# HGRN2 intra-chunk scores: the two widest decay levels share one PSUM bank, with changes to the PE/DVE handshake and the interleaved projection matmuls

A Trainium2 kernel in raw Bass, reviewed for correctness before it was run.

## The reference

~~~python
import math
import jax, jax.numpy as jnp
from jax import lax
import numpy as np
D_MODEL = 1024
BATCH = 1
SEQ = 2048
DEPTH = 1
D_MIX = D_MODEL
HG_HEADS = 4
HG_DK = 128
HG_DV = 128
HG_WIDTH = HG_HEADS * HG_DV
HG_CHUNK = 64
AT_HEADS = 8
AT_HEAD_DIM = 64
AT_WIDTH = AT_HEADS * AT_HEAD_DIM
DILATED_PATTERNS = ((128, 1), (512, 4), (2048, 16))
ATT_BLOCK = 128
ROPE_THETA = 10000.0
NORM_EPS = 1e-6
IN_SPLITS = (HG_HEADS * HG_DK, HG_HEADS * HG_DK, HG_WIDTH, HG_WIDTH,
             AT_WIDTH, AT_WIDTH, AT_WIDTH, AT_WIDTH)
IN_COLS = sum(IN_SPLITS)
kernel_name = "hgrn2_dilated_attn_parallel_hybrid"
def rms_norm(x, w):
    xf = x.astype(jnp.float32)
    y = xf * lax.rsqrt(jnp.mean(xf * xf, axis=-1, keepdims=True) + NORM_EPS)
    return y * w.astype(jnp.float32)
def rope(x, positions):
    half = x.shape[-1] // 2
    inv_freq = 1.0 / (ROPE_THETA ** (jnp.arange(half, dtype=jnp.float32) / half))
    ang = positions.astype(jnp.float32)[:, None] * inv_freq[None, :]
    cos = jnp.cos(ang)[:, None, :]
    sin = jnp.sin(ang)[:, None, :]
    x1, x2 = x[..., :half], x[..., half:]
    return jnp.concatenate([x1 * cos - x2 * sin, x2 * cos + x1 * sin], axis=-1)
def hgrn2_mixer(q, f_logit, i, lb):
    B, S, H, DK = q.shape
    DV = i.shape[-1]
    C = HG_CHUNK
    nC = S // C
    log_f = jnp.logaddexp(jnp.log(lb), jnp.log1p(-lb) + jax.nn.log_sigmoid(f_logit))
    k = -jnp.expm1(log_f)
    q = jax.nn.silu(q)
    def chunks(t):
        return t.reshape(B, nC, C, H, t.shape[-1]).transpose(1, 0, 3, 2, 4)
    causal = (jnp.arange(C)[:, None] >= jnp.arange(C)[None, :])[:, :, None]
    def step(state, inp):
        qc, kc, vc, gc = inp
        b = jnp.cumsum(gc, axis=2)
        o_inter = jnp.einsum('bhck,bhkv->bhcv', qc * jnp.exp(b), state)
        diff = b[:, :, :, None, :] - b[:, :, None, :, :]
        decay = jnp.exp(jnp.where(causal, diff, -jnp.inf))
        scores = jnp.einsum('bhtk,bhtsk,bhsk->bhts', qc, decay, kc)
        o_intra = jnp.einsum('bhts,bhsv->bhtv', scores, vc)
        b_last = b[:, :, -1:, :]
        k_dec = kc * jnp.exp(b_last - b)
        new_state = jnp.exp(b_last[:, :, 0, :])[..., None] * state + \
            jnp.einsum('bhsk,bhsv->bhkv', k_dec, vc)
        return new_state, o_inter + o_intra
    state0 = jnp.zeros((B, H, DK, DV), jnp.float32)
    _, out = lax.scan(step, state0, (chunks(q), chunks(k), chunks(i), chunks(log_f)))
    return out.transpose(1, 0, 3, 2, 4).reshape(B, S, H, DV)
def dilated_window_attention(q, k, v, window, dilation):
    B, S, H, Dh = q.shape
    span = window // dilation
    assert span <= ATT_BLOCK
    BLK = ATT_BLOCK
    L = S // dilation
    nb = -(-L // BLK)
    Lp = nb * BLK
    def to_sub(t):
        t = t.reshape(B, L, dilation, H, Dh).transpose(0, 2, 3, 1, 4)
        return jnp.pad(t, ((0, 0), (0, 0), (0, 0), (0, Lp - L), (0, 0)))
    def band(t):
        tp = jnp.pad(t, ((0, 0), (0, 0), (0, 0), (BLK, 0), (0, 0)))
        tp = tp.reshape(B, dilation, H, nb + 1, BLK, Dh)
        return jnp.concatenate([tp[:, :, :, :-1], tp[:, :, :, 1:]], axis=-2)
    qb = to_sub(q).reshape(B, dilation, H, nb, BLK, Dh)
    kb = band(to_sub(k))
    vb = band(to_sub(v))
    s = jnp.einsum('bdhnqc,bdhnkc->bdhnqk', qb, kb) * (Dh ** -0.5)
    qi = jnp.arange(BLK)[:, None]
    kj = jnp.arange(2 * BLK)[None, :]
    dist = qi + BLK - kj
    key_idx = jnp.arange(nb)[:, None, None] * BLK + kj[None] - BLK
    valid = (dist >= 0)[None] & (dist <= span)[None] & (key_idx >= 0)
    s = jnp.where(valid, s, -jnp.inf)
    m = jnp.max(s, axis=-1, keepdims=True)
    p = jnp.exp(s - m)
    l = jnp.sum(p, axis=-1, keepdims=True)
    o = jnp.einsum('bdhnqk,bdhnkc->bdhnqc', p, vb) / l
    lse = (m + jnp.log(l))[..., 0]
    o = o.reshape(B, dilation, H, Lp, Dh)[:, :, :, :L].transpose(0, 3, 1, 2, 4).reshape(B, S, H, Dh)
    lse = lse.reshape(B, dilation, H, Lp)[..., :L].transpose(0, 3, 1, 2).reshape(B, S, H)
    return o, lse
def setup_inputs(seed: int = 0) -> dict:
    key = jax.random.key(seed)
    ks = jax.random.split(key, 8)
    x = jax.random.normal(ks[0], (BATCH, SEQ, D_MODEL), jnp.float32)
    norm_w = 1.0 + 0.02 * jax.random.normal(ks[1], (DEPTH, D_MODEL), jnp.float32)
    w_in = jax.random.normal(ks[2], (DEPTH, D_MODEL, IN_COLS), jnp.float32) * D_MODEL ** -0.5
    hgrn_lb_logits = 0.5 * jax.random.normal(ks[3], (DEPTH + 1, HG_HEADS * HG_DK), jnp.float32)
    hg_norm_w = 1.0 + 0.02 * jax.random.normal(ks[4], (DEPTH, HG_HEADS * HG_DV), jnp.float32)
    w_out = jax.random.normal(ks[5], (DEPTH, D_MIX, D_MODEL), jnp.float32) * D_MIX ** -0.5
    final_norm_w = 1.0 + 0.02 * jax.random.normal(ks[6], (D_MODEL,), jnp.float32)
    return {"x": x, "norm_w": norm_w, "w_in": w_in, "hgrn_lb_logits": hgrn_lb_logits,
            "hg_norm_w": hg_norm_w, "w_out": w_out, "final_norm_w": final_norm_w}
def reference(x, norm_w, w_in, hgrn_lb_logits, hg_norm_w, w_out, final_norm_w):
    B, S, _ = x.shape
    positions = jnp.arange(S, dtype=jnp.int32)
    lb_table = jnp.cumsum(jax.nn.softmax(hgrn_lb_logits.astype(jnp.float32), axis=0), axis=0)
    split_points = list(np.cumsum(IN_SPLITS)[:-1])
    h = x
    for layer in range(DEPTH):
        u = rms_norm(h, norm_w[layer])
        proj = jnp.einsum('bsd,dc->bsc', u, w_in[layer].astype(jnp.float32))
        hg_q, hg_f, hg_i, hg_z, at_q, at_k, at_v, at_z = jnp.split(proj, split_points, axis=-1)
        lb = jnp.clip(lb_table[layer], 1e-6, 1.0 - 1e-6).reshape(HG_HEADS, HG_DK)
        o_hg = hgrn2_mixer(hg_q.reshape(B, S, HG_HEADS, HG_DK),
                           hg_f.reshape(B, S, HG_HEADS, HG_DK),
                           hg_i.reshape(B, S, HG_HEADS, HG_DV), lb)
        g = hg_norm_w[layer].astype(jnp.float32).reshape(HG_HEADS, HG_DV)
        o_hg = o_hg * lax.rsqrt(jnp.mean(o_hg * o_hg, axis=-1, keepdims=True) + NORM_EPS) * g
        o_hg = o_hg.reshape(B, S, HG_WIDTH) * jax.nn.silu(hg_z)
        q = rope(at_q.reshape(B, S, AT_HEADS, AT_HEAD_DIM), positions)
        k = rope(at_k.reshape(B, S, AT_HEADS, AT_HEAD_DIM), positions)
        v = at_v.reshape(B, S, AT_HEADS, AT_HEAD_DIM)
        outs, lses = [], []
        for window, dilation in DILATED_PATTERNS:
            o_i, lse_i = dilated_window_attention(q, k, v, window, dilation)
            outs.append(o_i)
            lses.append(lse_i)
        mix_w = jax.nn.softmax(jnp.stack(lses, axis=0), axis=0)[..., None]
        o_at = jnp.sum(mix_w * jnp.stack(outs, axis=0), axis=0)
        o_at = o_at.reshape(B, S, AT_WIDTH) * jax.nn.silu(at_z)
        mixed = jnp.concatenate([o_hg, o_at], axis=-1)
        y = jnp.einsum('bsc,cd->bsd', mixed, w_out[layer].astype(jnp.float32))
        h = h + y.astype(h.dtype)
    return rms_norm(h, final_norm_w).astype(x.dtype)
_drawn_inputs = setup_inputs
def setup_inputs(seed=0):
    import zlib
    import numpy as np
    out = dict(_drawn_inputs(seed))
    spreads = {}
    factors = {'norm_w': 4.613, 'hgrn_lb_logits': 2.71, 'hg_norm_w': 7.514, 'final_norm_w': 2.738}
    for name, (base, spread) in spreads.items():
        noise = np.random.default_rng([zlib.crc32(name.encode()), seed]).standard_normal(out[name].shape)
        drawn = base * np.exp(spread * noise) if base else spread * noise
        out[name] = __import__('jax').numpy.asarray(drawn.astype(out[name].dtype))
    for name, factor in factors.items():
        out[name] = (out[name] * factor).astype(out[name].dtype)
    return out
~~~

## The kernel before

This version passed the check below.

Parts that the change does not touch are left out, as marked.

~~~python
import itertools
from contextlib import ExitStack
import numpy as np
import concourse.bass as bass
from concourse import mybir
F32 = mybir.dt.float32
F32R = mybir.dt.float32r
I32 = mybir.dt.int32
ALU = mybir.AluOpType
ACT = mybir.ActivationFunctionType
P = 128
SEQ, D = 2048, 1024
KT_N = D // P
TILES = SEQ // P
HG_UNITS, AT_UNITS = 4, 4
DENSE = HG_UNITS
AT_BLOCKS = AT_UNITS * 4
AT_TILES = AT_UNITS * 16
HG_PIECES = 4 * (2 * HG_UNITS + 3)
GC = 256
PIECES = 4
X_SLOTS = 4
Q_SLOTS = 3
NEAR_SLOTS = 3
FAR_SLOTS = 6
AT_SLOTS = 3
MX_SLOTS = 4
BLOCKS = 4
BT = SEQ // BLOCKS
CH = BT // P
HD = 64
EPS = 1e-6
PARTS = 8
LEVELS = 5
MASKED = -1e30
ONE = 1
HG_BLOCKS = HG_UNITS * BLOCKS
HG_TILES = ((3, 3, 3, 3), (4, 4, 4, 4), (4, 4, 4, 4), (2, 3, 6, 5))
SPLIT_AT = (1, 4, 7, 10)
def hg_steps():
    steps = [("N", 0, 0), ("G", 0, 0), ("G", 0, 1), ("P", 0, 0)] + [("V", 0, i) for i in range(2)]
    steps += [("G", 0, 2), ("G", 0, 3), ("K", 0, 0), ("L", 0, 0), ("P", 0, 1)]
    steps += [("V", 0, 2), ("V", 0, 3)] + [("T", 0, t) for t in range(4)]
    for n in range(HG_BLOCKS):
        u, b = divmod(n, BLOCKS)
        tile = sum(HG_TILES[u][:b]) + (4 if u == 0 else 0)
        tiles = [("T", u, tile + i) for i in range(HG_TILES[u][b])]
        steps.append(("M", u, b))
        if n + 1 < HG_BLOCKS:
            steps += [("K", *divmod(n + 1, BLOCKS)), ("L", *divmod(n + 1, BLOCKS))]
        if b == 0 and u > 0:
            steps += [("V", u, 2), ("V", u, 3)]
        if n + 2 < HG_BLOCKS:
            steps.append(("P", *divmod(n + 2, BLOCKS)))
        else:
            steps += tiles[:2]
# ... lines 57 to 70 left out
HG_STEPS = hg_steps()
# ... lines 72 to 89 left out
def far_runs(tile):
    runs, kk, many = [], 0, tile // CH % BLOCKS + 1
    while kk < many:
        run = min(many - kk, FAR_SLOTS - far_slot(tile, kk) % FAR_SLOTS)
        runs.append((kk, run))
        kk += run
    return runs
def far_loads(tile):
    return sum(len(far_runs(z)) for z in range(tile % 2, tile + 1, 2))
def build(nc, x, w_groups, w_units, w_out, norm_w, gate_g, lb_logits, final_w, rope, near_mask, far_mask, tri_masks, out):
    vg_dram = nc.dram_tensor("values_gates", (HG_UNITS, SEQ, GC), F32, kind="Internal").ap()
    v_dram = nc.dram_tensor("values", (2, SEQ, GC), F32, kind="Internal").ap()
    mixed_dram = nc.dram_tensor("mixed", (SEQ, D // 2), F32, kind="Internal").ap()
    at_dram = nc.dram_tensor("attended", (D // 2, SEQ), F32, kind="Internal").ap()
    wt_dram = nc.dram_tensor("mix_weights", (AT_BLOCKS, 2, 2, BT), F32, kind="Internal").ap()
    stat_dram = nc.dram_tensor("far_stats", (AT_BLOCKS, BT * 4), F32, kind="Internal").ap()
    with ExitStack() as ctx:
        BASE = 1152
        def at(name, start, shape, dt=F32):
            return nc.alloc_sbuf_tensor_at(name, [P] + list(shape), dt, offset=BASE + 4 * start)
        def sem(name):
            return ctx.enter_context(nc.semaphore(name))
        bank = [ctx.enter_context(nc.psum_tensor(f"bank{i}", [P, 512], F32)) for i in range(8)]
        U_HI, U_LO, W_AT, STAGE, IDENT, SG, VG, ROOM_AT, NW = 0, 16384, 32768, 40960, 41984, 42112, 42368, 42880, 57040
        ROOM = NW - ROOM_AT
# ... lines 115 to 149 left out
        q_in = r.take(BT)
        st = r.take(CH, P)
        k_tok = r.take(CH, P)
        states = [r.take(CH, P) for _ in range(2)]
# ... lines 154 to 196 left out
        w16, _ = take("w16", [2, 2, CH])
        u_raw = at("u_raw", U_LO, [KT_N, SEQ])
        wo_hi = [u_hi[:, :, 512 * s:512 * s + 512] for s in range(2)]
        wo_lo = [u_lo[:, :, 512 * s:512 * s + 512] for s in range(2)]
        wo_raw = [u_raw[:, :, 512 * s:512 * s + 512] for s in range(2)]
        strips = iter([U + SEQ * k + D + 512 * z for U in (U_HI, U_LO) for k in range(KT_N) for z in range(2)])
        def late(name, shape, dt=F32):
            where = [next(strips) for _ in range(int(np.prod(shape)) // 512)]
            assert where[-1] - where[0] < D
            return at(name, where[0], shape, dt)
        mT_hi = [late(f"mT_hi{s}", [KT_N, P], F32R) for s in range(2)]
        mT_lo = [late(f"mT_lo{s}", [KT_N, P], F32R) for s in range(2)]
        xr = [late(f"xr{s}", [D]) for s in range(MX_SLOTS)]
        hh = [late(f"hh{s}", [D]) for s in range(2)]
        hsq, fw = late("hsq", [D]), late("fw", [D])
        at_in = [late(f"at_in{s}", [4, P]) for s in range(AT_SLOTS)]
        mx = [late(f"mx{s}", [D // 2]) for s in range(MX_SLOTS)]
        last_gate = late("last_gate", [BT])
        ms_f, rs_f, o_half = at("ms_f", STAGE, [TILES]), at("rs_f", STAGE + TILES, [TILES]), at("o_half", STAGE + 2 * TILES, [1])
        def gate_of(n):
            return last_gate[:, :] if n == AT_BLOCKS - 1 else gate[:, :]
        def y_bank(t, half):
            return ((bank[0], bank[7]) if t == 0 or t % 2 else (bank[3], bank[6]))[half]
        def turn_bank(t):
            return (bank[0], bank[7])[t] if t < 2 else bank[1 + t % 2]
        const_ready, tri_landed, lb_landed = sem("const_ready"), sem("tri_landed"), sem("lb_landed")
        lb_step, lb_ready, g_landed = sem("lb_step"), sem("lb_ready"), sem("g_landed")
        x_landed0, x_landed1, xsq_done = sem("x_landed0"), sem("x_landed1"), sem("xsq_done")
        rstd_done, xn_done, xT_done = sem("rstd_done"), sem("xn_done"), sem("xT_done")
        un_done, uhi_done, ulo_done = sem("un_done"), sem("uhi_done"), sem("ulo_done")
        w_landed0, w_landed1, hi_done = sem("w_landed0"), sem("w_landed1"), sem("hi_done")
        lo_done, vz_ready, sig_done = sem("lo_done"), sem("vz_ready"), sem("sig_done")
        gate_done, gated, vg_stored0 = sem("gate_done"), sem("gated"), sem("vg_stored0")
        vg_stored1, q_ready, f_ready = sem("vg_stored1"), sem("q_ready"), sem("f_ready")
        sq_done, f_read, q_read = sem("sq_done"), sem("f_read"), sem("q_read")
        fk_ready, lev_ready, lev_mm = sem("fk_ready"), sem("lev_ready"), sem("lev_mm")
        lev_read, kt_mm, kt_read = sem("lev_read"), sem("kt_mm"), sem("kt_read")
        u_mm, st_ready, o_mm = sem("u_mm"), sem("st_ready"), sem("o_mm")
        osq_done, rs_done, out_done0 = sem("osq_done"), sem("rs_done"), sem("out_done0")
        out_done1, vg_loaded0, vg_loaded1 = sem("out_done1"), sem("vg_loaded0"), sem("vg_loaded1")
        out_stored0, out_stored1, cur_ready = sem("out_stored0"), sem("out_stored1"), sem("cur_ready")
        passed_sp, passed_dve, passed_pool = sem("passed_sp"), sem("passed_dve"), sem("passed_pool")
        lb_cur = sem("lb_cur")
# ... lines 240 to 272 left out
        AHEAD = 12
        def fillers(tile, first, many):
            at_ = AHEAD + 6 * tile + first
            return fill[at_:at_ + many]
        def dst_of(piece):
            if piece < HG_PIECES:
# ... lines 279 to 281 left out
            if piece < HG_PIECES + 2:
                kind, half = 2, piece - HG_PIECES
            else:
                kind, half = divmod((piece - HG_PIECES - 2) % 6, 2)
            st_ = stage[piece % 2][:, :, :].rearrange("p a b -> p (a b)").rearrange("p (k c) -> p k c", k=4)
            rows = slice(4 * half, 4 * half + 4)
            if kind == 2:
                return z_hi[:, rows, :], z_lo[:, rows, :], st_
            cols = slice(P * kind, P * kind + P)
            return w_hi[1][:, rows, cols], w_lo[1][:, rows, cols], st_
        def gather_keys(queue, n, heads=(0, 1)):
            cols = slice((n % BLOCKS) * BT, (n % BLOCKS + 1) * BT)
            for h in heads:
                for z in range(2):
                    queue.dma_start(ks[h][64 * z:64 * z + 64, cols].bitcast(F32),
                                    turned[z][64 + 32 * h:96 + 32 * h, :, :].bitcast(F32)).then_inc(ks_landed[h], 16)
        def first_raw(i):
            return stage[i][:, :, :] if i < 2 else w_raw[:, 2 * (i - 2):2 * (i - 2) + 2, :]
        def vz_bank(t, beside):
            if beside == "queries":
                return bank[0]
            return {"prologue": (bank[7], bank[0]), "hgrn": (bank[7], bank[5]), "dense": (bank[1], bank[2])}[beside][t % 2]
        def value_bank(u, t):
            return "queries" if u == HG_UNITS - 1 and t >= 5 and t % 2 else "hgrn"
        def unit_pieces(v):
            first = HG_PIECES + 2 + 6 * (v - 1)
            return range(first, first + 6)
        ctx.enter_context(nc.allow_non_contiguous_dma(reason="strips of 512 bytes and more"))
        block = ctx.enter_context(nc.Block())
        @block.sync
        def _(sp):
# ... lines 313 to 410 left out
            def gather_queries(n, h):
                for z in range(2):
                    src = turned[z][32 * h:32 * h + 32, :, :].bitcast(F32).rearrange("p a b -> p (a b)")
                    sp.dma_start(qd[(2 * n + h) % Q_SLOTS][64 * z:64 * z + 64, :, :].bitcast(F32).rearrange("p a b -> p (a b)"),
                                 src[:, None, :].to_broadcast([32, 2, 2 * BT])).then_inc(qd_landed[h], 16)
            load_piece(2 * DENSE + 2, 2)
            load_piece(2 * DENSE + 2, 3)
# ... lines 418 to 424 left out
            for t in range(TILES):
                phase1_store(DENSE + 1, t, True)
                if t == 5:
                    after(qk_lo, 1)
# ... lines 429 to 448 left out
            def widen_weights(n):
                after(wt_stored, 16 * (n + 1))
                after(b_read, min(n + 3, AT_BLOCKS))
                for h in range(2):
                    sp.dma_start(wide[HD * h:HD * h + HD, :, :], wt_dram[n, :, h, :][None, :, :].to_broadcast([HD, 2, BT]))\
# ... lines 454 to 541 left out
        def _(pe):
            def split_matmuls(dst, lhs_hi, lhs_lo, rhs_hi, rhs_lo, done, pieces=None):
                for k in range(KT_N):
# ... lines 545 to 551 left out
                    yield last
            def run(matmuls):
                for _ in matmuls:
                    pass
            def phase1_tile(U, t, beside):
                if t >= 2:
                    pe.wait_ge(sig_done, U * 16 + (t - 1))
                if beside == "queries":
                    pe.wait_ge(q_read, HG_BLOCKS + ONE)
                if beside == "hgrn" and t % 2:
                    pe.wait_ge(st_ready, steps_before("M", ("T", U - 1, t)) + ONE)
                sl = slice(t * P, (t + 1) * P)
                yield from split_matmuls(vz_bank(t, beside)[:, 0:GC],
                                         lambda k: u_hi[:, k, sl], lambda k: u_lo[:, k, sl],
                                         lambda k: w_hi[0][:, k, :], lambda k: w_lo[0][:, k, :], vz_ready,
                                         U * 8 if t == 0 else None)
            pe.wait_ge(const_ready, 16 + 1)
            pe.sem_inc(lev_mm, LEVELS)
            def x_transposes(t):
                pe.wait_ge(xn_done, t + 1)
                if t >= 2:
                    pe.wait_ge(un_done, t - 1)
                for k in range(KT_N):
                    last = nc.tensor.transpose(bank[1 + 2 * (t % 2) + k // 4][:, (k % 4) * P:(k % 4 + 1) * P],
                                               xn[t % 2][:, k * P:(k + 1) * P], ident[:, :])
                last.then_inc(xT_done, 1)
            def idle_transposes(many):
                for _ in range(many):
                    nc.tensor.transpose(bank[5][:, 0:P], ident[:, :], ident[:, :])
            idle_transposes(28)
            x_transposes(0)
            idle_transposes(12)
            x_transposes(1)
            for t in range(TILES):
                if 1 <= t < TILES - 2:
                    x_transposes(t + 2)
                pe.wait_ge(ulo_done, t + 1)
                matmuls = phase1_tile(0, t, "prologue")
                if t == 0:
                    run(itertools.islice(matmuls, 16))
                    x_transposes(2)
                run(matmuls)
            level_ops = [(base_k, base_q), (lev8, lev8), (lev16, lev16), (lev32, lev32), (lev64, lev64)]
            COMPACT = 3
            def queries(u, b):
                n = BLOCKS * u + b
                if n == 0:
                    pe.wait_ge(sig_done, TILES)
                sl = slice(b * BT, (b + 1) * BT)
                pe.wait_ge(q_read, u * 4 + (b + ONE))
                yield from split_matmuls(bank[0][:, :], lambda k: w_hi[1][:, k, 0:P], lambda k: w_lo[1][:, k, 0:P],
                                         lambda k: u_hi[:, k, sl], lambda k: u_lo[:, k, sl], q_ready,
                                         u * 8 + 4 if b == 0 else None)
            def forgets(u, b):
                sl = slice(b * BT, (b + 1) * BT)
                pe.wait_ge(f_read, u * 4 + (b + ONE))
                yield from split_matmuls(bank[1][:, :], lambda k: w_hi[1][:, k, P:GC], lambda k: w_lo[1][:, k, P:GC],
                                         lambda k: u_hi[:, k, sl], lambda k: u_lo[:, k, sl], f_ready)
            def scan_block(u, b, beside, many):
                pe.wait_ge(lev_ready, u * 4 + (b + 1 + ONE))
                pe.wait_ge(kt_read, u * 4 + (b + ONE))
                for c in range(CH):
                    last = nc.tensor.transpose(bank[4][:, c * P:(c + 1) * P], kb[:, c * P:(c + 1) * P], ident[:, :])
                last.then_inc(kt_mm, 1)
                for l, (ka, qa) in enumerate(level_ops):
                    pe.wait_ge(lev_read, u * (4 * LEVELS) + (b * LEVELS + l + 1))
                    for c in range(CH):
                        if l == COMPACT:
                            last = nc.tensor.matmul(bank[2 + l % 2][0:64, c * 64:(c + 1) * 64], ka[:, c * P:c * P + 64],
                                                    qa[:, c * P + 64:(c + 1) * P], start=True, stop=True)
                        elif 0 < l < LEVELS - 1:
                            later = qa[:, c * P:(c + 1) * P].rearrange("p (n s h) -> p n s h", s=2, h=4 << l)[:, :, 1, :]
                            last = nc.tensor.matmul(bank[2 + l % 2][:, c * P // 2:(c + 1) * P // 2],
                                                    ka[:, c * P:(c + 1) * P], later, start=True, stop=True)
                        elif l == 0:
                            last = nc.tensor.matmul(bank[2 + l % 2][:, c * P:(c + 1) * P], ka[:, c * P:(c + 1) * P],
                                                    qa[:, c * P:(c + 1) * P], start=True, stop=True)
                        else:
                            last = nc.tensor.matmul(bank[2 + l % 2][0:64, c * P + 64:(c + 1) * P],
                                                    ka[:, c * P:c * P + 64], qa[:, c * P + 64:(c + 1) * P],
                                                    start=True, stop=True)
                    last.then_inc(lev_mm, 1)
                    run(itertools.islice(beside, many))
                pe.wait_ge(kt_read, u * 4 + (b + 1 + ONE))
                pe.wait_ge(vg_loaded[b % 2], u * 32 + 16 * (b // 2 + 1))
                pe.wait_ge(st_ready, u * 4 + (b + ONE))
                pe.wait_ge(sig_done, TILES + steps_before("T", ("M", u, b)) // 2 * 2)
                for c in range(CH):
                    last = nc.tensor.matmul(bank[5][:, c * P:(c + 1) * P], k_tok[:, c, :], vg_blk[b % 2][:, c, 0:P],
                                            start=True, stop=True)
                last.then_inc(u_mm, 1)
                run(beside)
            def read_out(u, b):
                pe.wait_ge(st_ready, u * 4 + (b + 1 + ONE))
                pe.wait_ge(out_done0, u * 2 + (b + 1) // 2 + ONE)
                pe.wait_ge(out_done1, u * 2 + (b // 2 + ONE))
                for c in range(CH):
                    nc.tensor.matmul(bank[6][:, c * P:(c + 1) * P], st[:, c, :], vg_blk[b % 2][:, c, 0:P],
                                     start=True, stop=False)
                    last = nc.tensor.matmul(bank[6][:, c * P:(c + 1) * P], q_in[:, c * P:(c + 1) * P],
                                            states[b % 2][:, c, :], start=False, stop=True)
                last.then_inc(o_mm, 1)
            def value_tile(u, t):
                yield from phase1_tile(u + 1, t, value_bank(u, t))
            started = set()
            for at_, (kind, u, b) in enumerate(HG_STEPS):
                if kind == "P":
                    if (kind, u, b) not in started:
                        run(queries(u, b))
                    run(forgets(u, b))
                elif kind == "M":
                    after_it = next((k, v, z) for k, v, z in HG_STEPS[at_ + 1:] if k in "PT")
                    started.add(after_it)
                    if after_it[0] == "P":
                        scan_block(u, b, queries(*after_it[1:]), 3)
                    else:
                        scan_block(u, b, value_tile(*after_it[1:]), 5)
                elif kind == "O":
                    read_out(u, b)
                elif kind == "T" and (kind, u, b) not in started:
                    run(value_tile(u, b))
            def filler_matmuls(kind, n, part):
                v, b = divmod(n, BLOCKS)
                bk = bank[filler_bank(kind, n)]
                if part == 0:
                    if kind == "A":
                        pe.wait_ge(lo_done, HG_PIECES - 4 if v == 0 else unit_pieces(v)[2])
                        if n >= 1:
                            pe.wait_ge(a_read, 1)
                        if n >= 2:
                            pe.wait_ge(b_read, n)
                    elif kind == "B":
                        pe.wait_ge(lo_done, HG_PIECES - 4 if v == 0 else unit_pieces(v)[4])
                        if n >= 1:
                            pe.wait_ge(b_read, 1)
                        if n >= 2:
                            pe.wait_ge(z_done, n - 1)
                    else:
                        pe.wait_ge(lo_done, HG_PIECES + 2 if v == 0 else unit_pieces(v)[5] + 1)
                        pe.wait_ge(a_read, min(n + 2, AT_BLOCKS))
                        if n + 1 == AT_BLOCKS:
                            pe.wait_ge(b_read, AT_BLOCKS)
                sl = slice(b * BT, (b + 1) * BT)
                if kind == "Z":
                    wh, wl = z_hi[:, :, :], z_lo[:, :, :]
                else:
                    cols = slice(0, P) if kind == "A" else slice(P, GC)
                    wh, wl = w_hi[1][:, :, cols], w_lo[1][:, :, cols]
                k = part
# ... lines 701 to 706 left out
            def filler(kind, n, part):
                for _ in filler_matmuls(kind, n, part):
                    pass
            def output_matmuls(t, half, k):
                if k == 0:
                    pe.wait_ge(mlo_done, t + 1)
                    if t == 0:
                        pe.wait_ge(wo_lo_pool, 2 * half + 2)
                        pe.wait_ge(wo_lo_dve, 2 * half + 2)
                        if half == 1:
                            pe.wait_ge(mlo_done, 2)
                    elif t == 1:
                        pe.wait_ge(hsum_done, half + 1)
                    elif t == 2:
                        pe.wait_ge(s_taken, 4 * AT_TILES)
                        pe.wait_ge(o_read, AT_TILES)
                    else:
                        pe.wait_ge(hsum_done, 2 * (t - 2) + half + 1)
                bk = y_bank(t, half)
                yield nc.tensor.matmul(bk[:, :], mT_hi[t % 2][:, k, :], wo_hi[half][:, k, :], start=(k == 0), stop=False)
                yield nc.tensor.matmul(bk[:, :], mT_hi[t % 2][:, k, :], wo_lo[half][:, k, :], start=False, stop=False)
                last = nc.tensor.matmul(bk[:, :], mT_lo[t % 2][:, k, :], wo_hi[half][:, k, :], start=False, stop=(k == KT_N - 1))
                if k == KT_N - 1:
                    last.then_inc(y_ready, 1)
                yield last
            out_fill = [(t, half, k) for t, half in ((0, 0), (0, 1), (1, 0)) for k in range(KT_N)]
            def between(T, first, many):
                if T <= AT_TILES - 4:
                    return itertools.chain.from_iterable(filler_matmuls(*f) for f in fillers(T, first, many))
                at_ = 6 * (T - (AT_TILES - 3)) + first - 2
                return itertools.chain.from_iterable(output_matmuls(*f) for f in out_fill[max(at_, 0):at_ + many])
            def mixed_transposes(t):
                pe.wait_ge(mx_landed[t % MX_SLOTS], 16 * (t // MX_SLOTS + 1))
# ... lines 740 to 755 left out
            for t in range(TILES):
                run(phase1_tile(DENSE + 1, t, "dense"))
            for kind, n, part in fill[0:AHEAD]:
                filler(kind, n, part)
            def key_tiles(h, T):
# ... lines 761 to 766 left out
                return bass.AP(tensor=own.tensor, offset=own.offset + b * BT + 32 * j, ap=[own.ap[0], [step, 2], [P, CH], [1, 32]])
            def scores(T, beside):
                n, j = divmod(T, CH)
                v, g = divmod(n, BLOCKS)
# ... lines 771 to 782 left out
                def far_scores(h):
# ... lines 784 to 786 left out
                    for z in range(2):
                        next(beside, None)
                        last = nc.tensor.matmul(bank[2 + h][:, 0:P * (g + 1)], q[h][:, z, j::CH], keys, start=(z == 0), stop=(z == 1))
                    last.then_inc(s_ready, 1)
                if j == 0:
                    if g == 0 and n >= 1:
                        run(itertools.islice(beside, 5))
                    near_scores(0)
                    far_scores(0)
                    run(itertools.islice(beside, 2))
                    near_scores(1).then_inc(s_ready, 1)
                    far_scores(1)
                else:
# ... lines 800 to 802 left out
                    far_scores(1)
                for _ in beside:
                    pass
                if j == 1 and n >= 1:
# ... lines 807 to 831 left out
            def weigh(T):
# ... lines 833 to 836 left out
                for kk in range(lo, 2):
                    for h in range(2):
                        hs = slice(HD * h, HD * h + HD)
                        nc.tensor.matmul(bank[6][hs, near_o:near_o + P], near_v[:, (T - 1 + kk) % NEAR_SLOTS, hs], pT[0][:, 2 * h + kk, :],
                                         start=(kk == lo), stop=(kk == 1))
# ... lines 842 to 854 left out
            def turn_weights(n):
                pe.wait_ge(wts_ready, n + 1)
                pe.wait_ge(pt_far0, 4 * (n + 1))
                nc.tensor.matmul(bank[5][0:16, 0:P], w16[:, :, :, :].rearrange("p f h c -> p (f h c)"), ident[:, :],
                                 start=True, stop=True).then_inc(wt_mm, 1)
            for T in range(AT_TILES):
                scores(T, between(T, 0, 2))
# ... lines 862 to 904 left out
        def _(act):
# ... lines 906 to 914 left out
            def split_unit_hi(piece):
                hi, _, raw = dst_of(piece)
                act.wait_ge(w_landed[piece % 2], 16 * (piece // 2))
                nc.scalar.copy(hi, raw).then_inc(hi_done, 1)
            def phase1_tile(U, t, beside):
                vz = vz_bank(t, beside)
                act.wait_ge(vz_ready, U * 16 + (t + 1))
# ... lines 922 to 1020 left out
            def take_output(T):
# ... lines 1022 to 1027 left out
                half = 2 * P * (T % 2)
                nc.scalar.copy(o_nf[:, :, j * P:(j + 1) * P], bank[6][:, half:half + 2 * P].rearrange("p (f t) -> p f t", f=2)).then_inc(o_read, 1)
            def exp_differences(n):
                act.wait_ge(diff_done, n + 1)
# ... lines 1032 to 1104 left out
        def _(pool):
# ... lines 1106 to 1111 left out
            def split_unit_lo(piece):
                hi, lo, raw = dst_of(piece)
                pool.wait_ge(hi_done, piece + 1)
                nc.gpsimd.tensor_tensor(lo, raw, hi.bitcast(F32), ALU.subtract).then_inc(lo_done, 1)
            def phase1_tile(U, t, beside):
                z = vg_tile[t % 2][:, P:GC]
                if not (isinstance(U, int) and U >= HG_UNITS):
# ... lines 1119 to 1251 left out
        def _(dve):
# ... lines 1253 to 1270 left out
            for step in range(TILES + 2):
# ... lines 1272 to 1298 left out
                if step == 5:
# ... lines 1300 to 1305 left out
                    settle()
                    tick(nc.vector.tensor_scalar(lb_all, lb_all, 1e-6, 1.0 - 1e-6, ALU.max, ALU.min))
                    settle()
                    nc.vector.tensor_scalar(omlb_all, lb_all, -1.0, 1.0, ALU.mult, ALU.add).then_inc(lb_ready, 1)
            dve.wait_ge(ulo_done, TILES)
            tick(nc.vector.memset(st, 0.0))
            tick(nc.vector.memset(Rb, 1.0))
            dve.wait_ge(tri_landed, 16)
            dve.sem_inc(lev_read, 2)
            def halves(ap, h):
                v_ = ap.rearrange("p (n s h) -> p n s h", s=2, h=h)
# ... lines 1317 to 1321 left out
            def hg_part():
                for kind, u, b in HG_STEPS:
# ... lines 1324 to 1329 left out
                    elif kind == "L":
                        dve.wait_ge(fk_ready, u * 4 + (b + 1 + ONE))
                        dve.wait_ge(q_read, u * 4 + (b + 1 + ONE))
                        dve.wait_ge(lev_mm, u * 20 + (5 * b + 1))
                        settle()
                        f4 = fb.rearrange("p (n j) -> p n j", j=4)
# ... lines 1336 to 1370 left out
                        for l, (h, lev) in enumerate(((8, lev8), (16, lev16), (32, lev32), (64, lev64))):
                            dve.wait_ge(lev_mm, u * 20 + (5 * b + l + 2))
                            if l == 0:
                                settle()
# ... lines 1375 to 1384 left out
                            settle(q_scaled)
                            q_copied = tick(nc.vector.tensor_copy(l1, to_copy[1]))
                            pair = tot[h].rearrange("p (n s) -> p n s", s=2)
                            tick(tt(tot[2 * h], pair[:, :, 0], pair[:, :, 1]))
                            settle(k_copied)
                            k_scaled = tick(tt(k0, k0, bc(tot[h], 1, h)))
                            settle(q_copied)
                            if h < 64:
                                q_scaled = tick(tt(q1, q1, bc(tot[h], 0, h)))
                            else:
                                dve.wait_ge(o_mm, u * 4 + (b + ONE))
                                i0, i1 = halves(q_in, h)
                                tick(tt(i1, q1, bc(tot[h], 0, h)))
                                tick(nc.vector.tensor_copy(i0, q0))
                        settle()
                        dve.sem_inc(lev_ready, 1)
                    elif kind == "M":
                        dve.wait_ge(o_mm, u * 4 + (b + ONE))
                        if b == 0:
                            tick(nc.vector.memset(states[0][:, 0, :], 0.0))
                        for l in range(LEVELS):
                            dve.wait_ge(lev_mm, u * 20 + (5 * b + l + 1 + LEVELS))
                            dve.wait_ge(lev_read, u * 20 + (5 * b + l + 2))
                            dve.sem_inc(passed_dve, 1)
                            settle()
                            src = bank[2 + l % 2][:, :].rearrange("p (c t) -> p c t", c=CH)
                            half = bank[2 + l % 2][:, 0:BT // 2].rearrange("p (c t) -> p c t", c=CH)
                            if l == 0:
                                last = nc.vector.copy_predicated(st, tri[:, l:l + 1, :].to_broadcast([P, CH, P]), src)
                            elif l < 3:
                                h = 4 << l
                                sel = tri[:, l:l + 1, 0:P // 2].to_broadcast([P, CH, P // 2])
                                into = st.rearrange("p c (n s h) -> p c n s h", s=2, h=h)[:, :, :, 1, :]
                                last = nc.vector.copy_predicated(into, sel.rearrange("p c (n h) -> p c n h", h=h),
                                                                 half.rearrange("p c (n h) -> p c n h", h=h))
                            elif l == 3:
                                tick(nc.vector.tensor_copy(st[0:32, :, 32:64], half[0:32, :, 0:32]))
                                last = nc.vector.tensor_copy(st[64:96, :, 96:128], half[32:64, :, 32:64])
                            else:
                                last = nc.vector.tensor_copy(st[0:64, :, 64:128], src[0:64, :, 64:128])
                            last.then_inc(lev_read, 1)
                        dve.wait_ge(u_mm, u * 4 + (b + 1 + ONE))
                        for c in range(CH):
                            if b == BLOCKS - 1 and c == CH - 1:
                                continue
                            settle()
                            nxt = states[b % 2][:, c + 1, :] if c < CH - 1 else states[(b + 1) % 2][:, 0, :]
                            tick(nc.vector.scalar_tensor_tensor(out=nxt, in0=states[b % 2][:, c, :],
                                                                scalar=tot[128][:, c:c + 1],
                                                                in1=bank[5][:, c * P:(c + 1) * P],
                                                                op0=ALU.mult, op1=ALU.add))
                        dve.wait_ge(lev_read, u * 20 + (5 * b + LEVELS + 2))
                        settle()
                        dve.sem_inc(st_ready, 1)
                    elif kind == "Z":
                        dve.wait_ge(rs_done, u * 4 + (b + 1 + ONE))
                        for c in range(CH):
                            last = (nc.vector.scalar_tensor_tensor(
                                out=vg_blk[b % 2][:, c, P:GC], in0=bank[6][:, c * P:(c + 1) * P],
                                scalar=rs_o[:, c:c + 1], in1=vg_blk[b % 2][:, c, P:GC], op0=ALU.mult, op1=ALU.mult))
                        last.then_inc((out_done0, out_done1)[b % 2], 1)
# ... lines 1446 to 1479 left out
            def lows(T, far):
# ... lines 1481 to 1483 left out
                for h in range(2):
                    first = 2 if j == 0 else 1
                    dve.wait_ge(s_ready, 3 * T + (2 + h if far else first))
                    if T >= 1:
                        dve.wait_ge(pt_mm, 3 * (T - 1) + (2 + h if far else 1))
                    if far:
                        src, msk, dst = bank[2 + h][:, 0:P * (g + 1)], far_m[:, BT - P * (g + 1):], p_far[:, h, 0:P * (g + 1)]
                    else:
                        src, msk, dst = bank[1][:, h * 2 * P + lo:(h + 1) * 2 * P], near_m[:, lo:], p_near[:, h, lo:]
                    stt = (st_far if far else st_near)[n % 2]
                    nc.vector.tensor_tensor_reduce(out=dst, in0=src, in1=msk, scale=1.0, scalar=3e38, op0=ALU.add, op1=ALU.min,
                                                   accum_out=stt[:, j, h:h + 1]).then_inc(s_taken, 1)
            def take_far0(T):
# ... lines 1497 to 1500 left out
            def differences(n):
# ... lines 1502 to 1505 left out
                settle()
                tick(tt(top[:, :, :], near[:, :, 0:2], far[:, :, 0:2], ALU.min))
                settle()
                tick(tt(ea[:, :, :], top[:, :, :], near[:, :, 0:2], ALU.subtract))
# ... lines 1510 to 1529 left out
            def out_weights_lo(j):
                dve.wait_ge(wo_hi_done, j + 1)
                rows = slice(2 * (j % 4), 2 * (j % 4) + 2)
                tt(wo_lo[j // 4][:, rows, :], wo_raw[j // 4][:, rows, :], wo_hi[j // 4][:, rows, :].bitcast(F32), ALU.subtract)\
                    .then_inc(wo_lo_dve, 1)
# ... lines 1535 to 1539 left out
            def residual(z, q):
                dve.wait_ge(y_ready, 2 * z + q + 1)
                dve.wait_ge(xr_landed[z % MX_SLOTS], 16 * (z // MX_SLOTS + 1))
                if z >= 2:
                    dve.wait_ge(fin_stored[z % 2], 16 * (z // 2))
                cols = slice(512 * q, 512 * q + 512)
                tt(hh[z % 2][:, cols], y_bank(z, q)[:, :], xr[z % MX_SLOTS][:, cols], ALU.add).then_inc(hsum_done, 1)
            rope_a(0)
# ... lines 1548 to 1629 left out
def kernel(x, norm_w, w_in, hgrn_lb_logits, hg_norm_w, w_out, final_norm_w):
# ... lines 1631 to 1664 left out
    args = [nc.dram_tensor(k, a.shape, mybir.dt.from_np(a.dtype), kind="ExternalInput").ap() for k, a in arrays.items()]
    out = nc.dram_tensor("out_0", (SEQ, D), F32, kind="ExternalOutput").ap()
# ... lines 1667 to 1670 left out
~~~

## The change

The two widest levels of the in-chunk score computation each need only a 64 by 64 product per chunk. The change packs both into bank 3: even chunks go to partitions 0–63, odd chunks to 64–127, with one 128-column strip per level. PE can then issue levels 3 and 4 back to back after a single wait, and DVE copies them out once both are finished. The independent projection matmuls that fill PE's waits are regrouped into three larger runs after levels 0, 1 and 2.

~~~diff
--- before.py
+++ after.py
@@ -31,8 +31,9 @@
 HD = 64
 EPS = 1e-6
 PARTS = 8
 LEVELS = 5
+COMPACT = 3
 MASKED = -1e30
 ONE = 1
 HG_BLOCKS = HG_UNITS * BLOCKS
 HG_TILES = ((3, 3, 3, 3), (4, 4, 4, 4), (4, 4, 4, 4), (2, 3, 6, 5))
@@ -214,8 +215,11 @@
         last_gate = late("last_gate", [BT])
         ms_f, rs_f, o_half = at("ms_f", STAGE, [TILES]), at("rs_f", STAGE + TILES, [TILES]), at("o_half", STAGE + 2 * TILES, [1])
         def gate_of(n):
             return last_gate[:, :] if n == AT_BLOCKS - 1 else gate[:, :]
+        def level_cols(l, i):
+            first = P * (l - COMPACT) + 64 * i
+            return slice(first, first + 64)
         def y_bank(t, half):
             return ((bank[0], bank[7]) if t == 0 or t % 2 else (bank[3], bank[6]))[half]
         def turn_bank(t):
             return (bank[0], bank[7])[t] if t < 2 else bank[1 + t % 2]
@@ -591,9 +595,8 @@
                     run(itertools.islice(matmuls, 16))
                     x_transposes(2)
                 run(matmuls)
             level_ops = [(base_k, base_q), (lev8, lev8), (lev16, lev16), (lev32, lev32), (lev64, lev64)]
-            COMPACT = 3
             def queries(u, b):
                 n = BLOCKS * u + b
                 if n == 0:
                     pe.wait_ge(sig_done, TILES)
@@ -613,26 +616,24 @@
                 for c in range(CH):
                     last = nc.tensor.transpose(bank[4][:, c * P:(c + 1) * P], kb[:, c * P:(c + 1) * P], ident[:, :])
                 last.then_inc(kt_mm, 1)
                 for l, (ka, qa) in enumerate(level_ops):
-                    pe.wait_ge(lev_read, u * (4 * LEVELS) + (b * LEVELS + l + 1))
+                    pe.wait_ge(lev_read, u * (4 * LEVELS) + (b * LEVELS + min(l, COMPACT) + 1))
                     for c in range(CH):
-                        if l == COMPACT:
-                            last = nc.tensor.matmul(bank[2 + l % 2][0:64, c * 64:(c + 1) * 64], ka[:, c * P:c * P + 64],
+                        if l >= COMPACT:
+                            half = slice(64 * (c % 2), 64 * (c % 2) + 64)
+                            last = nc.tensor.matmul(bank[3][half, level_cols(l, c // 2)], ka[:, c * P:c * P + 64],
                                                     qa[:, c * P + 64:(c + 1) * P], start=True, stop=True)
-                        elif 0 < l < LEVELS - 1:
+                        elif l > 0:
                             later = qa[:, c * P:(c + 1) * P].rearrange("p (n s h) -> p n s h", s=2, h=4 << l)[:, :, 1, :]
                             last = nc.tensor.matmul(bank[2 + l % 2][:, c * P // 2:(c + 1) * P // 2],
                                                     ka[:, c * P:(c + 1) * P], later, start=True, stop=True)
-                        elif l == 0:
+                        else:
                             last = nc.tensor.matmul(bank[2 + l % 2][:, c * P:(c + 1) * P], ka[:, c * P:(c + 1) * P],
                                                     qa[:, c * P:(c + 1) * P], start=True, stop=True)
-                        else:
-                            last = nc.tensor.matmul(bank[2 + l % 2][0:64, c * P + 64:(c + 1) * P],
-                                                    ka[:, c * P:c * P + 64], qa[:, c * P + 64:(c + 1) * P],
-                                                    start=True, stop=True)
                     last.then_inc(lev_mm, 1)
-                    run(itertools.islice(beside, many))
+                    if l < COMPACT:
+                        run(itertools.islice(beside, many))
                 pe.wait_ge(kt_read, u * 4 + (b + 1 + ONE))
                 pe.wait_ge(vg_loaded[b % 2], u * 32 + 16 * (b // 2 + 1))
                 pe.wait_ge(st_ready, u * 4 + (b + ONE))
                 pe.wait_ge(sig_done, TILES + steps_before("T", ("M", u, b)) // 2 * 2)
@@ -662,11 +663,11 @@
                 elif kind == "M":
                     after_it = next((k, v, z) for k, v, z in HG_STEPS[at_ + 1:] if k in "PT")
                     started.add(after_it)
                     if after_it[0] == "P":
-                        scan_block(u, b, queries(*after_it[1:]), 3)
+                        scan_block(u, b, queries(*after_it[1:]), 5)
                     else:
-                        scan_block(u, b, value_tile(*after_it[1:]), 5)
+                        scan_block(u, b, value_tile(*after_it[1:]), 8)
                 elif kind == "O":
                     read_out(u, b)
                 elif kind == "T" and (kind, u, b) not in started:
                     run(value_tile(u, b))
@@ -1402,9 +1403,9 @@
                         dve.wait_ge(o_mm, u * 4 + (b + ONE))
                         if b == 0:
                             tick(nc.vector.memset(states[0][:, 0, :], 0.0))
                         for l in range(LEVELS):
-                            dve.wait_ge(lev_mm, u * 20 + (5 * b + l + 1 + LEVELS))
+                            dve.wait_ge(lev_mm, u * 20 + (5 * b + (l + 1 if l < COMPACT else LEVELS) + LEVELS))
                             dve.wait_ge(lev_read, u * 20 + (5 * b + l + 2))
                             dve.sem_inc(passed_dve, 1)
                             settle()
                             src = bank[2 + l % 2][:, :].rearrange("p (c t) -> p c t", c=CH)
@@ -1416,13 +1417,19 @@
                                 sel = tri[:, l:l + 1, 0:P // 2].to_broadcast([P, CH, P // 2])
                                 into = st.rearrange("p c (n s h) -> p c n s h", s=2, h=h)[:, :, :, 1, :]
                                 last = nc.vector.copy_predicated(into, sel.rearrange("p c (n h) -> p c n h", h=h),
                                                                  half.rearrange("p c (n h) -> p c n h", h=h))
-                            elif l == 3:
-                                tick(nc.vector.tensor_copy(st[0:32, :, 32:64], half[0:32, :, 0:32]))
-                                last = nc.vector.tensor_copy(st[64:96, :, 96:128], half[32:64, :, 32:64])
                             else:
-                                last = nc.vector.tensor_copy(st[0:64, :, 64:128], src[0:64, :, 64:128])
+                                src = bank[3][:, level_cols(l, 0).start:level_cols(l, CH // 2).start].rearrange("p (c t) -> p c t", t=64)
+                                for z in range(2):
+                                    into = st.rearrange("p (i z) t -> p z i t", z=2)[:, z]
+                                    if l == COMPACT:
+                                        tick(nc.vector.tensor_copy(into[0:32, :, 32:64], src[64 * z:64 * z + 32, :, 0:32]))
+                                        last = nc.vector.tensor_copy(into[64:96, :, 96:128], src[64 * z + 32:64 * z + 64, :, 32:64])
+                                    else:
+                                        last = nc.vector.tensor_copy(into[0:64, :, 64:128], src[64 * z:64 * z + 64, :, :])
+                                    if z == 0:
+                                        tick(last)
                             last.then_inc(lev_read, 1)
                         dve.wait_ge(u_mm, u * 4 + (b + 1 + ONE))
                         for c in range(CH):
                             if b == BLOCKS - 1 and c == CH - 1:
~~~

## The check

The check is the build for the chip, then a run in the instruction-level simulator with its race detector on. The run must end, and the outputs must be finite and agree with the reference within bounds. The ways it can end:

A. it passes
B. a data race: two accesses to the same memory (SBUF, PSUM or DRAM) that nothing orders, a PSUM bank conflict among them
C. a semaphore race: a wait that different increments can meet, or an increment or clear that is not ordered with a wait and can change what the wait sees
D. deadlock or hang: instructions wait on each other for ever, whether the build finds the cycle, the simulator stops, or the run times out
E. NaN or inf turns up in an output or on the way
F. wrong values: finite, but they differ from the reference by more than the check allows
G. a read of memory that was never written or still holds another tile's data, or an access out of bounds
H. the build refuses the kernel: no space, an operand or instruction that the hardware rules do not allow, or a check of the builder such as low-precision accumulation
I. the chip stops the program with an error

## The review, before the run

**Bank 3, PE writes against DVE reads.** Level 1, level 3 and level 4 now all use bank 3.
- `lev_read` starts at 2. The PE wait `b * LEVELS + min(l, COMPACT) + 1` for l = 3 and 4 is therefore 5b+4, which means two levels of this block have been read. Those are levels 0 and 1, so level 1 is out of the bank.
- Level 4 may write while DVE reads level 2, but level 2 sits in bank 2.
- DVE must not read level 3 while PE still writes level 4 to the same bank. `lev_mm` starts at 5, and DVE's wait for l ≥ 3 is 5b + LEVELS + LEVELS = 5b+10. PE reaches that value only after level 4, so the collision is closed.

**Bank reuse in the next block.** The z = 0 copies carry only a tick, and `lev_read` rides on the z = 1 copy.
- PE does not rely on `lev_read` alone. `scan_block` first waits on `lev_ready`, which DVE raises in step L of the next block.
- That step comes after M in DVE's order and follows a `settle()`. All reads of banks 2 and 3 are therefore complete first.
- After the last block, `read_out` waits on `st_ready`, which also follows `settle()`. The dense tiles and attention reuse the banks after that.

**Counts.** PE still raises `lev_mm` five times per block and DVE still raises `lev_read` five times. The waits in step L on `lev_mm`, which protect `lev8` to `lev64`, keep their meaning.

**Deadlock.**
- DVE level 2 needs 5b+8. PE gives that after level 0 is read. PE levels 3 and 4 need only levels 0 and 1 read, so there is no cycle.
- The filler changes from 5 runs of 3 to 3 runs of 5 for queries, and from 5 of 5 to 3 of 8 for value tiles. The 24 matmuls fit, and `run(beside)` drains any rest.
- With `b == 0`, the weight-piece waits inside `queries` now arrive earlier: k = 2 comes before level 2 instead of after it, and k = 4 comes before level 3 instead of after level 4. In the old order both already preceded `u_mm`. A new cycle would need a piece producer that waits on level 2, 3 or 4 but not on `u_mm`. DVE's M step is in order and itself ends on `u_mm`, so it cannot be that producer. Some ACT, POOL and SP code is hidden, which leaves a little doubt.
- Value tiles run beside M only for n = 14 and 15, at t = 5 and 11. Both take the "queries" bank 0, so the `st_ready` wait for bank 5 does not apply.

**Layout.**
- CH = 4. `level_cols` gives columns 0–63 and 64–127 for level 3, and 128–191 and 192–255 for level 4.
- Chunk c = 2i+z lands at partitions 64z and strip i. DVE's `"p (i z) t -> p z i t"` uses the same c.
- Level 3 keeps the old mapping per chunk: rows 0–31 go to `st[0:32, :, 32:64]` and rows 32–63 go to `st[64:96, :, 96:128]`. Level 4 goes to `st[0:64, :, 64:128]`. Shapes are [32, 2, 32] and [64, 2, 64] on both sides.
- Every byte read was written by this block's matmuls.

**Hardware rules.**
- Outputs at partition 64 with M = 64 select a column tile. The Trainium skill's tensor-engine page says the output's start partition picks the column tile, at 0/32/64/96. `weigh` already writes `bank[6][hs, …]` at 64.
- Each product is `start=True, stop=True`, so clearing written-bits in a shared bank loses no partial sum. The skill's PSUM page says the clear touches bits and not data.
- DVE copies start at partitions 0, 32, 64 and 96 with legal heights. Moving partitions between input and output was already done by `half[32:64]` into `st[64:96]`.

**DVE ordering on `st`.** The regions of levels 3 and 4 are disjoint. Each level begins with a `lev_read` wait and `settle()`, and `st_ready` follows both. The wait on `o_mm` still protects `st` against the previous `read_out`.

**Numerics.** Operands and products are unchanged; only their PSUM address moves.

**Least trusted place.** The earlier weight-piece waits inside `queries`, then the fp32 matmul at column tile 64.

A 0.88, B 0.03, C 0.01, D 0.03, E 0.005, F 0.015, G 0.005, H 0.02, I 0.005

Forecast: A

## The result

The version passed the check. It also gave the right result on a Trainium2 chip.

## An earlier try

An earlier version of this change failed with a data race:

~~~text
PsumBankConflict: PSUM bank conflict (core 0): DVE READ(bank3) and the earlier PE WRITE(bank3) both use PSUM bank 3, partitions 0-31, and nothing orders them: the earlier instruction is PE instruction #782 and engine DVE is only synchronized with PE instructions through #779. Two engines may not access one 2048-byte PSUM bank within the same 32-partition quadrant at the same time, reads included and whether or not their bytes overlap (here partitions 0-63 on PE and 0-31 on DVE): the bank is one single-ported RAM per partition and the hardware does not arbitrate. On trn2 the NEFF runs to completion and NRT reports TRAINIUM_NC_ERROR_TYPE_PSUM_COLLISION (NRT_EXEC_COMPLETED_WITH_ERR, code 1004), a colliding read can return corrupted data and a colliding Activation or DVE write is mostly dropped; measured for every pairing of a PE write, an Activation read or write and a DVE read or write in one block, clean across quadrants and across banks. Order the two with a semaphore wait, or put them on different banks. (neuron-cc's scheduler fences such pairs, in a pass concourse does not run; Tile serializes the accesses to each PSUM bank.)
[cut]
~~~

From that version to this one:

~~~diff
--- before.py
+++ after.py
@@ -1398,19 +1398,19 @@
                                 tick(tt(i1, q1, bc(tot[h], 0, h)))
                                 tick(nc.vector.tensor_copy(i0, q0))
                         settle()
                         dve.sem_inc(lev_ready, 1)
                     elif kind == "M":
                         dve.wait_ge(o_mm, u * 4 + (b + ONE))
                         if b == 0:
                             tick(nc.vector.memset(states[0][:, 0, :], 0.0))
                         for l in range(LEVELS):
-                            dve.wait_ge(lev_mm, u * 20 + (5 * b + l + 1 + LEVELS))
+                            dve.wait_ge(lev_mm, u * 20 + (5 * b + (l + 1 if l < COMPACT else LEVELS) + LEVELS))
                             dve.wait_ge(lev_read, u * 20 + (5 * b + l + 2))
                             dve.sem_inc(passed_dve, 1)
                             settle()
                             src = bank[2 + l % 2][:, :].rearrange("p (c t) -> p c t", c=CH)
                             half = bank[2 + l % 2][:, 0:BT // 2].rearrange("p (c t) -> p c t", c=CH)
                             if l == 0:
                                 last = nc.vector.copy_predicated(st, tri[:, l:l + 1, :].to_broadcast([P, CH, P]), src)
                             elif l < 3:
                                 h = 4 << l
~~~

## Which parts matter

Each of these was run through the same check:

- the change without its part at lines 595 to 622 (from `COMPACT = 3`) of the kernel before: gave wrong values ("output 0 (1, 2048, 1024): relative error 6.767e-01 (under 2e-2 is asked for); farthest at (0, 418, 585): 9.616580963134766 for -5.79669189453125")
- the change without its part at lines 626 to 634 (from `elif l == 0:`) of the kernel before: passed the check
- the change without its part at lines 1406 to 1424 (from `dve.wait_ge(lev_mm, u * 20 + (5 * b + l + 1 + LEVELS))`) of the kernel before: failed with a data race ("PsumBankConflict: PSUM bank conflict (core 0): DVE READ(bank3) and the earlier PE WRITE(bank3) both use PSUM bank 3, partitions 0-31, and nothing orders them: the earlier instruction is PE instruction #782 and engine DVE is only synchronized with PE instructions through #779. Two engines may not access one 2048-byte PSUM bank within the same 32-partition quadrant at the same time, reads included and whether or not their bytes overlap (here partitions 0-63 on PE and 0-31 on DVE): the bank is one single-ported RAM per partition and the hardware does not ar")

## Why

The change puts levels 1, 3 and 4 on bank 3, so the risk is PE writing the bank while DVE reads it.

**DVE reads level 3, PE writes level 4.** PE now issues both levels after the same wait, `min(l, COMPACT) + 1`, with nothing between them.
- `lev_mm` starts at 5 from `pe.sem_inc(lev_mm, LEVELS)`. In block b of unit 0 it reaches 5b+9 after level 3 and 5b+10 after level 4.
- DVE waits for `(l + 1 if l < COMPACT else LEVELS) + LEVELS`, which is 5b+10 for both late levels. It therefore reads these two levels only after PE's last write to the bank in that block.
- The earlier try differs in this wait alone. It kept `l + 1 + LEVELS`, so level 3 asked for 5b+9, and the check reported a bank conflict between a DVE read and a PE write of bank 3.
- Levels 3 and 4 use different columns, so no bytes overlap. The error text says that does not matter within one quadrant.
- The run without the whole DVE part gave the same conflict.

**PE writes level 3, DVE reads level 1.** `lev_read` starts at 2, so 5b+4 means that levels 0 and 1 have been read. Level 4 may start on the same count because it has left bank 2, where DVE may still be reading level 2. A wait one lower for level 3 would let PE write during the read of level 1; this was not run.

**The next block.** Only the last copy of each late level carries `lev_read`. Level 1 of the next block asks for 5(b+1)+2 = 5b+7, which all five levels must have reached. PE has also waited on `lev_ready`, which follows a `settle()` in a later DVE step, so the copies that are only ticked (z = 0, and at level 3 also the first z = 1 copy) should be covered. The bodies of `tick` and `settle` are not printed.

**Layout on both engines.** PE sends chunk c to partitions `64 * (c % 2)` and to `level_cols(l, c // 2)`. DVE reads it back with `"p (i z) t -> p z i t"`, so c = 2i+z on both sides. Level 3 occupies columns 0–127 and level 4 columns 128–255.

The run without the part at lines 595 to 622 shows how closely the two sides must match. There level 3 keeps its old packing. Level 4 falls into the new `else`, which writes full products to bank 2 while DVE reads bank 3. The strips that DVE reads still hold finite level 1 or level 3 data, and the relative error was 6.767e-01. The run mixes the two layout mismatches, so it does not give the share of each.

**The accumulate bits.** Every product is one matmul with `start=True, stop=True`. Clearing the written-bits of the shared bank loses no partial sum.

**The interleaved matmuls.** The run without the part at lines 626 to 634 passed. Without it, the filler call is also made after levels 3 and 4, and the old `else` branch is never reached. The guard `if l < COMPACT` is therefore scheduling, not correctness. In either form `run(beside)` issues whatever is left.

**Not settled.** The new filler counts 5 and 8 were not tried alone, nor was `min(l, COMPACT)` on its own. The old wait for level 4, 5b+5, would appear merely stricter: level 2's read needs only 5b+8 on `lev_mm`, which PE gives before level 3. That wait ran only together with the old packing, in the kernel before, which passed, and in the run without lines 595 to 622, which gave wrong values and did not hang.

## On a chip

The simulator can only model bank conflicts and the placement of 64-column products at partition 64; a run on a chip tests them, and this version gave the right result on a Trainium2 chip. The Trainium skill's PSUM page says that the hardware does not arbitrate a collision: the program runs to its end with an error status, and a colliding read mostly returns wrong data. That one correct result does not by itself show that no accesses came close to colliding.

## The review in hindsight

The forecast was right. The deciding step was "DVE's wait for l ≥ 3 is 5b + LEVELS + LEVELS = 5b+10. PE reaches that value only after level 4, so the collision is closed." The earlier try, with 5b+9 for level 3, failed at exactly this point. The layout check, chunk by chunk on both engines, covered what the run without the PE part broke.

"Least trusted place" named the earlier weight-piece waits and the column tile at partition 64; neither failed. The `lev_mm` wait, where the earlier try went wrong, was rightly not in that list, because the review had already closed it with numbers.

One small gap is in the remark on ticked copies. It names the z = 0 copies, but at level 3 the first z = 1 copy is also only ticked; the same `lev_ready` argument applies to it. The review also did not say whether the guard `if l < COMPACT` is needed; the run without it passed.

## What to carry to other kernels

When two producer steps are moved into the same quadrants of one PSUM bank and issued back to back, the reader of the first must wait for the last of those writes, not only for its own data. Disjoint columns do not help, because a bank conflict is judged per bank and 32-partition quadrant. Recount each wait that used the old bank alternation, in both directions, and trace one index through the writer's packing and the reader's unpacking together.
